# A change to a kernel

A Trainium2 kernel in raw Bass. Each change is traced through the code before it is run; then its result is given, and at the end why.

## The inputs

From the reference program:

~~~python
D_MODEL = 1024
BATCH = 1
SEQ = 1024
DEPTH = 1
DEC_BATCH = 8
DEC_SEQ = 4
PAST_LEN = 8192
PAGE_SIZE = 128
MLA_HEADS = 8
Q_RANK = 384
KV_RANK = 256
NOPE_DIM = 64
ROPE_DIM = 32
V_DIM = 64
ROPE_THETA = 10000.0
SOFTMAX_SCALE = (NOPE_DIM + ROPE_DIM) ** -0.5
Q_BLOCK = 128
RWKV_HEADS = 8
RWKV_HEAD = 64
RWKV_DIM = RWKV_HEADS * RWKV_HEAD
W_LORA = 64
A_LORA = 64
G_LORA = 128
SHIFT_DIM = 3 * RWKV_DIM + W_LORA + A_LORA + G_LORA
GN_EPS = 64e-5
IN_DIM = Q_RANK + KV_RANK + ROPE_DIM + SHIFT_DIM + 2 * D_MODEL
IN_SPLITS = (Q_RANK, Q_RANK + KV_RANK, Q_RANK + KV_RANK + ROPE_DIM, Q_RANK + KV_RANK + ROPE_DIM + SHIFT_DIM)
RWKV_SPLITS = (RWKV_DIM, 2 * RWKV_DIM, 3 * RWKV_DIM, 3 * RWKV_DIM + W_LORA, 3 * RWKV_DIM + W_LORA + A_LORA)
FFN_DIM = 2816
PLE_DIM = 256
NORM_EPS = 1e-6
kernel_name = "mla_rwkv7_gated_macaron_decode_step"
~~~

The reference program's inputs, by name, type and shape:

~~~text
x_prompt: float32 [1, 1024, 1024]
x_sample: float32 [8, 4, 1024]
p_prompt: float32 [1, 1, 1024, 256]
p_sample: float32 [1, 8, 4, 256]
cache_ckv: float32 [1, 640, 128, 256]
cache_kpe: float32 [1, 640, 128, 32]
state_wkv: float32 [1, 8, 8, 64, 64]
state_shift: float32 [1, 8, 1792]
page_table: int32 [8, 64]
ffn1_pre_g: float32 [1, 1024]
ffn1_wg: float32 [1, 1024, 2816]
ffn1_wu: float32 [1, 1024, 2816]
ffn1_wd: float32 [1, 2816, 1024]
ffn1_post_g: float32 [1, 1024]
mix_pre_g: float32 [1, 1024]
w_in: float32 [1, 1024, 4512]
q_norm_g: float32 [1, 384]
w_uq: float32 [1, 384, 768]
kv_norm_g: float32 [1, 256]
w_uk: float32 [1, 256, 8, 64]
w_uv: float32 [1, 256, 8, 64]
w_oa: float32 [1, 512, 1024]
rwkv_mu: float32 [1, 1792]
rwkv_w0: float32 [1, 512]
rwkv_w_up: float32 [1, 64, 512]
rwkv_a0: float32 [1, 512]
rwkv_a_up: float32 [1, 64, 512]
rwkv_g_up: float32 [1, 128, 512]
rwkv_k_k: float32 [1, 512]
rwkv_k_a: float32 [1, 512]
rwkv_r_k: float32 [1, 8, 64]
rwkv_ln_w: float32 [1, 512]
rwkv_ln_b: float32 [1, 512]
w_ob: float32 [1, 512, 1024]
w_out: float32 [1, 1024, 1024]
mix_post_g: float32 [1, 1024]
ffn2_pre_g: float32 [1, 1024]
ffn2_wg: float32 [1, 1024, 2816]
ffn2_wu: float32 [1, 1024, 2816]
ffn2_wd: float32 [1, 2816, 1024]
ffn2_post_g: float32 [1, 1024]
ple_pre_g: float32 [1, 1024]
w_ple_gate: float32 [1, 1024, 1024]
w_ple_proj: float32 [1, 256, 1024]
ple_post_g: float32 [1, 1024]
~~~

## The kernel

This version passes the check below. Parts that the changes do not touch are left out, as marked.

~~~python
from contextlib import ExitStack
import numpy as np
import concourse.bass as bass
from concourse import mybir
F32 = mybir.dt.float32
F32R = mybir.dt.float32r
I32 = mybir.dt.int32
ALU = mybir.AluOpType
ACT = mybir.ActivationFunctionType
AX = mybir.AxisListType
P = 128
D_MODEL, SEQ, DEC_BATCH, DEC_SEQ = 1024, 1024, 8, 4
# ... lines 13 to 19 left out
MLA_HEADS, Q_RANK, KV_RANK, NOPE, ROPE, V_DIM = 8, 384, 256, 64, 32, 64
# ... lines 21 to 88 left out
class Norm:
# ... lines 90 to 99 left out
    def act_squares(self, act, x):
        if self.summed:
            return
        for c in range(self.chunks):
            if c == 0:
                act.activation(self.total[:, 0:T], x[:, 0, :], ACT.Square).then_inc(self.sq_ready, 1)
                continue
# ... lines 107 to 130 left out
    def dve_diag(self, dve):
# ... lines 132 to 134 left out
        for a, b in self.SPANS:
            t0, t1 = a // P, -(-b // P)
            shape = [P, t1 - t0, P]
            dve.tensor_tensor(self.diag[:, t0:t1, :],
                              self.env.ident[:, :].rearrange("p (a n) -> p a n", a=1).broadcast_to(shape),
                              self.rs[:, t0:t1].rearrange("p (n a) -> p n a", a=1).broadcast_to(shape),
# ... lines 141 to 161 left out
def gain_split(nc, act, dve, x, g, hi, lo, hi_ready, lo_ready, first_weights, x_in=None):
    for c in range(x.shape[1]):
# ... lines 164 to 169 left out
        if dve is not None:
            dve.wait_ge(hi_ready, c + 1)
            dve.scalar_tensor_tensor(out=lo[:, c, :], in0=x[:, c, :], scalar=g[:, c:c + 1],
                                     in1=hi[:, c, :], op0=ALU.mult, op1=ALU.subtract).then_inc(lo_ready, 1)
def ffn_phase(nc, env, name, x, g_col, wgu, wd, buf, x_src=None, reading=None):
    NS = NF // 2
    LOOP_FROM, LOOP_TO = 3, NS - 1
    with Phase(nc) as ctx:
# ... lines 178 to 186 left out
        after = NextNorm(nc, ctx, name, buf)
# ... lines 188 to 238 left out
        def _(sp):
# ... lines 240 to 247 left out
            def step(s, sv):
                for u in units(s)[1 if sv == 0 else 0:]:
                    load(s, sv, u)
            steps(sp, step)
# ... lines 252 to 260 left out
        def _(act):
# ... lines 262 to 273 left out
            def step(s, sv):
# ... lines 275 to 295 left out
            for s in range(LOOP_FROM):
                step(s, s)
            with act.Fori(0, (LOOP_TO - LOOP_FROM + 1) // 2 - 1) as i:
                for k in range(2):
                    step(i * 2 + (LOOP_FROM + k), LOOP_FROM + k)
            for s in range(LOOP_TO - 1, NS + 1):
                step(s, s)
        @block.vector
        def _(dve):
# ... lines 305 to 340 left out
            def step(s, sv):
# ... lines 342 to 377 left out
            for s in range(LOOP_FROM):
                step(s, s)
            with dve.Fori(0, (LOOP_TO - LOOP_FROM + 1) // 2 - 1) as i:
                for k in range(2):
                    step(i * 2 + (LOOP_FROM + k), LOOP_FROM + k)
            for s in range(LOOP_TO - 1, NS + 1):
                step(s, s)
# ... lines 385 to 388 left out
        def _(pe):
# ... lines 390 to 402 left out
            def step(s, sv):
# ... lines 404 to 423 left out
            steps(pe, step)
class Units:
    def __init__(self, nc, ctx, name, src, cols, per=1):
# ... lines 427 to 432 left out
        self.raw, self.hi, self.lo = sb("raw", F32), sb("hi", F32R), sb("lo", F32R)
# ... lines 434 to 445 left out
    def split_lo(self, dve, i, k):
        dve.wait_ge(self.hi_done, i * 2 + (k + 1))
        dve.tensor_tensor(self.lo[:, k % 2, :], self.raw[:, k % 2, :], self.hi[:, k % 2, :],
# ... lines 449 to 451 left out
    def product(self, pe, out, k, first, chunks, x_hi, x_lo, tokens, x_ready=None):
        for c in range(chunks):
            if x_ready is not None:
                pe.wait_ge(x_ready, c + 1)
            w = slice((first + c) * P, (first + c + 1) * P)
            mm = mm3(pe, out, self.hi[:, k % 2, w], self.lo[:, k % 2, w],
# ... lines 458 to 546 left out
def residual_phase(nc, env, name, x, g_col, coef, res, h_out, buf, stored, summed, last=False):
    with Phase(nc) as ctx:
# ... lines 549 to 577 left out
        def add_old(eng, c, done):
            eng.wait_ge(scaled, c + 1)
            eng.tensor_tensor(x[:, c, :], x[:, c, :], old[:, c, :], ALU.add).then_inc(done, 1)
# ... lines 581 to 600 left out
def pairs(eng, first, last, body):
    for k in range(2):
        body(first, k)
    with eng.Fori(first + 1, last) as i:
# ... lines 605 to 610 left out
def merge_phase(nc, env, x, oa_dram, yb_dram, proj, w_units):
    HC, NI = KC // 2, KC // 2
    with Phase(nc) as ctx:
# ... lines 614 to 632 left out
        def _(sp):
# ... lines 634 to 636 left out
            def step(i, k):
# ... lines 638 to 646 left out
            pairs(sp, 0, NI, step)
# ... lines 648 to 735 left out
        after = NextNorm(nc, ctx, "pl", buf)
# ... lines 737 to 998 left out
def prompt_attention_phase(nc, env, q_t, k_t, v, mask, oa_dram):
    H, NB = MLA_HEADS, SEQ // P
    with Phase(nc) as ctx:
# ... lines 1002 to 1086 left out
        def _(dve):
# ... lines 1088 to 1099 left out
            def normalise(qb):
# ... lines 1101 to 1105 left out
                dve.tensor_tensor(o_tok[:, qb % 2, :].rearrange("p (h v) -> p h v", h=H),
                                  ps_o[:, :].rearrange("p (h v) -> p h v", h=H),
                                  rinv[:, qb, :].rearrange("p (h a) -> p h a", a=1).broadcast_to([P, H, V_DIM]),
# ... lines 1109 to 1146 left out
def sample_attention_phase(nc, env, q_lat, q_pe, cache, page_table, row_number, same_query, new_rows, new_cols,
# ... lines 1148 to 1159 left out
    with Phase(nc) as ctx:
# ... lines 1161 to 1229 left out
        def _(sp):
            for m in range(QUAD):
                sp.dma_start(row_no[m * ROWS:(m + 1) * ROWS, :], row_number[0:ROWS, :]).then_inc(consts_in, 16)
            for dst, src in ((table[:, :], page_table.broadcast_to([P, NB * N_PAGES])),
# ... lines 1234 to 1283 left out
        def _(act):
# ... lines 1285 to 1292 left out
            def body(n, j):
                for t in range(NS):
# ... lines 1295 to 1301 left out
                    if not has_group(n - 1):
                        continue
# ... lines 1304 to 1321 left out
        def _(dve):
# ... lines 1323 to 1329 left out
            dve.tensor_tensor(own_s[0:NQ, :, :], ps_m[0:NQ, 0:T_DEC].rearrange("p (b n) -> p b n", b=NB),
                              mask[:, :].rearrange("p (a n) -> p a n", a=1).broadcast_to([NQ, NB, DEC_SEQ]),
# ... lines 1332 to 1343 left out
            def softmax(n, j, t):
# ... lines 1345 to 1358 left out
                if t == 1:
# ... lines 1360 to 1364 left out
                    dve.tensor_copy(top4[:, :, :], top[:, :].rearrange("p (a n) -> p a n", a=1)
                                    .broadcast_to([1, QUAD, NQ])).then_inc(max4, 1)
# ... lines 1367 to 1399 left out
            dve.tensor_tensor(acc[:, :, :], acc[:, :, :], inv[:, :].rearrange("p (n a) -> p n a", a=1)
                              .broadcast_to([P, NB, KV_RANK]), ALU.mult).then_inc(scaled, 1)
# ... lines 1402 to 1405 left out
            for half in range(2):
                r = slice(half * V_DIM, (half + 1) * V_DIM)
                ins = dve.tensor_copy(o_t[r, :, :], ps_s[r, half, 0:4 * T_DEC].rearrange("p (c t) -> p c t", c=4))
# ... lines 1409 to 1564 left out
                .then_inc(last_in, 16)
            sp.wait_ge(last_in, 16)
            sp.dma_start(new_shift, last[:, :, :]).then_inc(stored, 16)
            sp.wait_ge(stored, 16)
        @block.vector
        def _(dve):
            for n in range(2):
                dve.memset(padded[:, n, 0:1], 0.0).then_inc(zeroed, 1)
            dve.wait_ge(zeroed, 2)
            dve.wait_ge(loaded, 16 * 7)
            shift_mix(nc, dve, dve, padded[:, 0, :], diff, lw, mu[:, 0:1], (diffed, mixed), 0)
            shift_mix(nc, dve, dve, padded[:, 1, :], diff, lg, mu[:, 1:2], (diffed, mixed), 1)
        @block.scalar
        def _(act):
            act.wait_ge(mixed, 2)
            act.activation(lw[0:64, :], lw[0:64, :], ACT.Tanh).then_inc(acted, 1)
            act.wait_ge(mixed, 4)
            act.activation(lg[:, :], lg[:, :], ACT.Sigmoid).then_inc(acted, 1)
def rwkv_phase(nc, env, masks, lw, lg, proj, shift, params, lora_w, not_start, state_in, yb_dram,
               wkv_prompt, wkv_sample):
    LEVELS, GT, BANKS, HB = 4, 3, 7, P // 2
    HALVES = [slice(0, HB), slice(HB, P)]
    HEADS = [slice(0, 64), slice(64, P)]
    NI, GC = NPAIR * GT, GT * P
    WIDTH = [GC, GC, 2 * P + T_DEC]
    SAMPLE = 2 * P
    with Phase(nc) as ctx:
        def sb(n, shape):
            return ctx.enter_context(nc.sbuf_tensor(f"rw_{n}", shape, F32))
        def sem(n):
            return ctx.enter_context(nc.semaphore(f"rw_{n}"))
        starts, lora, par = sb("starts", [P, T]), sb("lora", [P, 3, RWKV_DIM]), sb("par", [P, NPAIR, N_PAR])
        padded = sb("padded", [P, GT, 3, 1 + GC])
        k, r, kk, kk2 = (sb(n, [P, GC]) for n in ("k", "r", "kk", "kk2"))
        sg, cum, e_r, to_end = (sb(n, [P, GC]) for n in ("sg", "cum", "e_r", "to_end"))
        a_in, gate, rk = sb("a_in", [P, GC]), sb("gate", [P, GC]), sb("rk", [P, GC])
        ar = sb("ar", [P, GT, GT, 2, P])
        bt, kt, bh, kh, v = (sb(n, [P, GT, GC]) for n in ("bt", "kt", "bh", "kh", "v"))
        g_out, bonus = sb("g_out", [P, 4, GC]), sb("bonus", [P, 4, GC])
        e_c = sb("e_c", [P, GT, 16])
        y, y_sq, y_inv = sb("y", [P, 2, GC]), sb("y_sq", [P, GC]), sb("y_inv", [P, GC])
        tok = sb("tok", [P, GT, 5, P])
        prod = sb("prod", [P, GT, 2, 4, HB])
        xx = sb("xx", [P, GT, 4, HB])
        step = sb("step", [P, GT, 2, HB])
        gh = sb("gh", [P, GT, 2, P])
        rg, y_in = sb("rg", [P, GT, P]), sb("y_in", [P, GT, P])
        b_exp, k_exp = sb("b_exp", [P, 16, P]), sb("k_exp", [P, 16, P])
        decay, trans, add = (sb(n, [P, 16, 64]) for n in ("decay", "trans", "add"))
        s, s_none = sb("s", [P, 2, 64]), sb("s_none", [P, 64])
        s0, s1 = sb("s0", [P, DEC_BATCH, 64]), sb("s1", [P, DEC_BATCH, 64])
        ps = ctx.enter_context(nc.psum_tensor("rw_ps", [P, 8, 512], F32))
        consts_in, zeroed, s0_in = sem("consts_in"), sem("zeroed"), sem("s0_in")
        loaded = [sem(f"loaded{g}") for g in range(GT)]
        done, by_act, by_dve = sem("done"), sem("by_act"), sem("by_dve")
        expanded, seeded, decayed, rg_done = (sem(n) for n in ("expanded", "seeded", "decayed", "rg_done"))
        k_diffed, k_mixed, r_diffed, r_mixed, v_diffed, v_mixed = (sem(n) for n in
            ("k_diffed", "k_mixed", "r_diffed", "r_mixed", "v_diffed", "v_mixed"))
        kk_done, squared, logged, rooted = (sem(n) for n in ("kk_done", "squared", "logged", "rooted"))
        scanned, ended, cum_read, exped = sem("scanned"), sem("ended"), sem("cum_read"), sem("exped")
        gate_done, kp_done, rk_done, kn_done, bb_done, a_ready = (sem(n) for n in
            ("gate_done", "kp_done", "rk_done", "kn_done", "bb_done", "a_ready"))
        kh_done, bh_done = sem("kh_done"), sem("bh_done")
        y_squared, y_rooted, y_scaled, affine, with_bonus, gated = (sem(n) for n in
            ("y_squared", "y_rooted", "y_scaled", "affine", "with_bonus", "gated"))
        y_stored = [sem("y_stored0"), sem("y_stored1")]
        s_stored = sem("s_stored")
        block = ctx.enter_context(nc.Block())
        strict4, level_mask, chunk_mask, seeds, ident_half = masks
        def halves(t):
            return 1 if t % NTILE == NTILE - 1 else 2
        def halves_to(t):
            return 2 * (t + 1) - (t + 1) // NTILE
        def pieces_to(i):
            return i + 1 + (i + 1) // GT
        def tiles_of(i):
            return range(i * GT, (i + 1) * GT)
        def start_of(i):
            g = tiles_of(i)
            first = [("turn", t, 0) for t in g]
# ... lines 1645 to 1651 stand in the diff
            rest = [("rgy", t, a) for t in g for a in range(halves(t))]
            return rest + [("trans", t, 0) for t in g] + [("add", t, 0) for t in g]
        def chain_of(i):
            chain = []
            for t in tiles_of(i):
                n = 1 if t % NTILE == NTILE - 1 else P // CHUNK
                chain += [("chain", t, c) for c in range(n)] + [("y", t, 0)]
            return chain
        AHEAD = ("w", "a", "mix_k", "scan", "g", "sq", "mix_r", "norm", "exp", "mix_v", "root", "kp", "kt", "rksum",
                 "ar_r", "kn", "ar_a")
        AFTER = ("mean", "ysq", "var", "yroot", "yscale", "ygate")
        def ahead_of(i):
            return [(kind, i, 0) for kind in AHEAD] if i < NI else []
        def after_of(i):
            return [(kind, i, 0) for kind in AFTER] if 0 <= i < NI else []
        def spread_of(i):
            return [("spread", t, 0) for t in tiles_of(i)]
        def merged(x, more):
            out = []
            for n, item in enumerate(x):
                out += [item] + more[n * len(more) // len(x):(n + 1) * len(more) // len(x)]
            return out
        jobs = ahead_of(0)
        for i in range(NI):
            beside = merged(ahead_of(i + 1), after_of(i - 2)) if i + 1 < NI else after_of(i - 2)
            now = merged(start_of(i), chain_of(i - 1)) if i else start_of(i)
            jobs += merged(now, spread_of(i) + beside) + rest_of(i)
        jobs += merged(chain_of(NI - 1), after_of(NI - 2)) + after_of(NI - 1)
        NO_PE = ("mix_k", "scan", "sq", "mix_r", "exp", "mix_v", "root", "kp", "kt", "ar_r", "kn", "ar_a", "ysq",
                 "yroot", "yscale", "ygate", "spread", "seed")
        pe_jobs = [job for job in jobs if job[0] not in NO_PE]
        index = {job: n for n, job in enumerate(pe_jobs)}
        turns = [job for job in pe_jobs if job[0] != "y"]
        bank_of = {job: m % BANKS for m, job in enumerate(turns)}
        before = {job: turns[m - BANKS] if m >= BANKS else None for m, job in enumerate(turns)}
        bank_of.update({job: BANKS for job in pe_jobs if job[0] == "y"})
        by = {"turn": by_act, "nv": by_act, "rgy": by_act, "add": by_act, "gh": by_act, "w": by_act, "a": by_act, "g": by_act,
              "var": by_act}
        out_by = {job: by.get(job[0], by_dve) for job in pe_jobs}
        emptied, counts = {}, {by_act.num: 0, by_dve.num: 0}
        for job in pe_jobs:
            counts[out_by[job].num] += 1
            emptied[job] = counts[out_by[job].num]
        def wait_out(eng, job):
            eng.wait_ge(out_by[job], emptied[job])
        def wait_done(eng, job):
            eng.wait_ge(done, index[job] + 1)
        def own(t):
            return t % GT
        def slot(t):
            return t // GT % GT
        def chunks(t):
            return DEC_BATCH if t % NTILE == NTILE - 1 else P // CHUNK
        def place(i):
            g = i % GT
            return i // GT, g, WIDTH[g], slice(g * GC, g * GC + WIDTH[g])
        def pieces(g, n, x):
            if g < GT - 1:
                return [(padded[:, g, n, 1:1 + GC], padded[:, g, n, 0:GC], x[:, 0:GC])]
            tail = padded[:, g, n, SAMPLE + 1:SAMPLE + 1 + DEC_BATCH * (DEC_SEQ + 1)]\
                .rearrange("p (b t) -> p b t", t=DEC_SEQ + 1)
            return [(padded[:, g, n, 1:1 + SAMPLE], padded[:, g, n, 0:SAMPLE], x[:, 0:SAMPLE]),
                    (tail[:, :, 1:], tail[:, :, 0:DEC_SEQ],
                     x[:, SAMPLE:SAMPLE + T_DEC].rearrange("p (b t) -> p b t", t=DEC_SEQ))]
        def by_tile(g, x, dst):
            if g < GT - 1:
                return [(ar[:, g, :, dst, :], x[:, 0:GC].rearrange("p (n t) -> p n t", t=P))]
            return [(ar[:, g, 0:2, dst, :], x[:, 0:SAMPLE].rearrange("p (n t) -> p n t", t=P)),
                    (ar[:, g, 2, dst, 0:T_DEC], x[:, SAMPLE:SAMPLE + T_DEC])]
        LOADS = [16, 16, 16 * 7]
        @block.sync
        def _(sp):
            def load(i):
                p, g, _, _ = place(i)
                if i >= GT:
                    sp.wait_ge(k_mixed, pieces_to(i - GT))
                    sp.wait_ge(r_mixed, pieces_to(i - GT))
                    sp.wait_ge(v_mixed, pieces_to(i - GT))
                units = proj[U_RW + p:U_RW + p + 9:4]
                if g == 0:
# ... lines 1732 to 1777 left out
        def _(pool):
# ... lines 1779 to 1785 left out
            pool.tensor_copy(seeds[:, 0, 0:HB:2], ident_half[:, 1:HB:2]).then_inc(zeroed, 1)
            for kind, i, _ in jobs:
                if kind == "scan":
# ... lines 1789 to 1792 left out
                    for lo, hi, c in [(0, GC, CHUNK)] if g < GT - 1 else [(0, SAMPLE, CHUNK), (SAMPLE, w, DEC_SEQ)]:
                        x = cum[:, lo:hi].rearrange("p (n t) -> p n t", t=c)
                        ins = pool.tensor_tensor(to_end[:, lo:hi].rearrange("p (n t) -> p n t", t=c),
                                                 x[:, :, c - 1:c].broadcast_to([P, (hi - lo) // c, c]), x,
# ... lines 1797 to 1826 left out
                elif kind == "spread":
# ... lines 1828 to 1832 left out
                    for dst, col in ((b_exp, 2), (k_exp, 3)):
                        pool.tensor_tensor(dst[:, 4 * o:4 * o + n, :],
                                           tok[:, o, col:col + 1, :].broadcast_to([P, n, P]),
                                           m.rearrange("p (n a) -> p n a", a=1).broadcast_to([P, n, P]),
# ... lines 1837 to 1841 left out
                    pool.tensor_tensor(decay[:, 4 * o:4 * o + n, :],
                                       ident_half.rearrange("p (a n) -> p a n", a=1).broadcast_to([P, n, 64]),
                                       e_c[:, slot(t), c0:c0 + n].rearrange("p (n a) -> p n a", a=1)
                                       .broadcast_to([P, n, 64]), ALU.mult).then_inc(decayed, 1)
        @block.scalar
        def _(act):
            act.wait_ge(consts_in, 16 * 5)
            for job in jobs:
                kind, i, _ = job
# ... lines 1851 to 1887 left out
                if kind in NO_PE or out_by[job] is not by_act:
                    continue
                bank = ps[:, bank_of[job], :]
                wait_done(act, job)
                if kind in ("w", "a", "g", "var"):
# ... lines 1893 to 1909 left out
                    continue
# ... lines 1911 to 1918 left out
                elif kind == "rgy":
                    half = job[2]
                    if t >= GT:
                        wait_out(act, ("y", t - GT, 0))
                    act.wait_ge(rg_done, halves_to(t - 1) + half + 1)
                    dst, src = y_in[:, o, HALVES[half]], bank[:, HB:P]
# ... lines 1925 to 1935 left out
        def _(dve):
# ... lines 1937 to 1940 left out
                dve.wait_ge(loaded[g], LOADS[g] * (p + 1))
                if n < 2:
                    for cur, prev, out in pieces(g, n, x):
                        dve.tensor_tensor(out, prev, cur, ALU.subtract).then_inc(diffed, 1)
                dve.wait_ge(diffed, pieces_to(i))
                for cur, prev, out in pieces(g, n, x):
                    dve.scalar_tensor_tensor(out=out, in0=out, scalar=par[:, p, PAR_MU + n:PAR_MU + n + 1], in1=cur,
                                             op0=ALU.mult, op1=ALU.add).then_inc(mixed, 1)
            for job in jobs:
                kind, i, a = job
                if kind == "seed":
                    o = own(i)
                    wait_out(dve, ("products", i, 1))
                    dve.tensor_tensor(xx[:, o, :, :], xx[:, o, :, :],
                                      ident_half.rearrange("p (a n) -> p a n", a=1).broadcast_to([P, 4, HB]),
                                      ALU.add).then_inc(seeded, 1)
                    continue
                if kind in NO_PE:
                    p, g, w, cols = place(i)
                    if kind == "mix_k":
                        wait(dve, kh_done, i)
                        wait(dve, a_ready, i)
                        mix(i, 1, k[:, :], k_diffed, k_mixed)
                        dve.wait_ge(k_mixed, pieces_to(i))
                        dve.tensor_scalar(kk[:, 0:w], k[:, 0:w], par[:, p, PAR_KK:PAR_KK + 1], None, ALU.mult)\
                            .then_inc(kk_done, 1)
                    elif kind == "scan":
                        wait_out(dve, ("w", i, 0))
                        dve.tensor_tensor_scan(cum[:, 0:w], starts[:, cols], sg[:, 0:w], 0.0, ALU.mult, ALU.add)\
                            .then_inc(scanned, 1)
                    elif kind == "mix_r":
                        mix(i, 0, r[:, :], r_diffed, r_mixed)
                    elif kind == "mix_v":
                        mix(i, 2, v[:, g, :], v_diffed, v_mixed)
                    elif kind == "kp":
                        wait_out(dve, ("a", i, 0))
                        dve.tensor_scalar(gate[:, 0:w], a_in[:, 0:w], -1.0, par[:, p, PAR_KA:PAR_KA + 1],
                                          ALU.add, ALU.mult).then_inc(gate_done, 1)
                        dve.wait_ge(gate_done, i + 1)
                        dve.scalar_tensor_tensor(out=k[:, 0:w], in0=gate[:, 0:w], scalar=1.0, in1=k[:, 0:w],
                                                 op0=ALU.add, op1=ALU.mult).then_inc(kp_done, 1)
                    elif kind == "kt":
                        dve.wait_ge(kp_done, i + 1)
                        dve.wait_ge(exped, i + 1)
                        dve.wait_ge(r_mixed, pieces_to(i))
                        dve.tensor_tensor(kt[:, g, 0:w], k[:, 0:w], cum[:, 0:w], ALU.mult)
                        dve.scalar_tensor_tensor(out=rk[:, 0:w], in0=r[:, 0:w], scalar=par[:, p, PAR_RK:PAR_RK + 1],
                                                 in1=k[:, 0:w], op0=ALU.mult, op1=ALU.mult).then_inc(rk_done, 1)
                    elif kind == "ar_r":
                        for (out, x), (_, e) in zip(by_tile(g, r, 1), by_tile(g, e_r, 1)):
                            dve.tensor_tensor(out, x, e, ALU.mult)
                    elif kind == "kn":
                        dve.wait_ge(rooted, i + 1)
                        dve.tensor_tensor(kk[:, 0:w], kk[:, 0:w], kk2[:, 0:w], ALU.mult).then_inc(kn_done, 1)
                        dve.wait_ge(kn_done, i + 1)
                        dve.tensor_tensor(a_in[:, 0:w], kk[:, 0:w], a_in[:, 0:w], ALU.mult).then_inc(bb_done, 1)
                    elif kind == "ar_a":
                        for (out, x), (_, e) in zip(by_tile(g, kk, 0), by_tile(g, sg, 0)):
                            dve.scalar_tensor_tensor(out=out, in0=x, scalar=-1.0, in1=e, op0=ALU.mult, op1=ALU.mult)
                        dve.wait_ge(bb_done, i + 1)
                        dve.tensor_tensor(bt[:, g, 0:w], a_in[:, 0:w], cum[:, 0:w], ALU.mult).then_inc(a_ready, 1)
                    elif kind == "yscale":
                        dve.wait_ge(y_rooted, i + 1)
                        dve.tensor_tensor(y[:, i % 2, 0:w], y[:, i % 2, 0:w], y_inv[:, 0:w], ALU.mult)\
                            .then_inc(y_scaled, 1)
                    continue
                bank = ps[:, bank_of[job], :]
                if kind in ("norm", "rksum", "mean"):
                    _, g, w, _ = place(i)
                    wait_done(dve, job)
                    if kind == "norm":
                        dve.tensor_scalar(kk2[:, 0:w], bank[:, 0:w], 1e-24, None, ALU.max).then_inc(by_dve, 1)
                    elif kind == "rksum":
                        dve.wait_ge(v_mixed, pieces_to(i))
                        wait(dve, gated, i - 3)
                        dve.tensor_tensor(bonus[:, i % 4, 0:w], bank[:, 0:w], v[:, g, 0:w], ALU.mult)\
                            .then_inc(by_dve, 1)
                    else:
                        dve.scalar_tensor_tensor(out=y[:, i % 2, 0:w], in0=bank[:, 0:w], scalar=-1.0 / 64,
                                                 in1=y[:, i % 2, 0:w], op0=ALU.mult, op1=ALU.add).then_inc(by_dve, 1)
# ... lines 2021 to 2029 stand in the diff
                    dve.tensor_tensor(prod[:, o, a, :, :], bank[:, HB:5 * HB].rearrange("p (m n) -> p m n", m=4),
# ... lines 2031 to 2045 stand in the diff
                    dve.tensor_tensor(rg[:, o, HALVES[a]], bank[:, 0:HB], ar[:, slot(t), o, 1, HALVES[a]], ALU.add)\
                        .then_inc(rg_done, 1)
                elif kind == "trans":
                    n = chunks(t)
                    m = slice(4 * o, 4 * o + n)
                    if t >= GT:
                        wait_done(dve, ("y", t - GT, 0))
                    dve.wait_ge(decayed, t + 1)
                    dve.tensor_tensor(trans[:, m, :], bank[:, 0:n * 64].rearrange("p (a n) -> p a n", a=n),
                                      decay[:, m, :], ALU.add).then_inc(by_dve, 1)
                elif kind == "chain":
                    if a == 0:
                        wait_out(dve, ("add", t, 0))
                    if lt < NTILE - 1:
                        c = lt * (P // CHUNK) + a
                        if c == 1 and t >= NTILE:
                            dve.wait_ge(s_stored, 32 * (t // NTILE))
                        dve.tensor_tensor(s[:, (c + 1) % 2, :], bank[:, 0:64], add[:, 4 * o + a, :], ALU.add)\
                            .then_inc(by_dve, 1)
                    else:
                        dve.tensor_tensor(s1[:, :, :], bank.rearrange("p (a n) -> p a n", n=64),
                                          add[:, 4 * o:4 * o + DEC_BATCH, :], ALU.add).then_inc(by_dve, 1)
                else:
                    w = P if lt < NTILE - 1 else T_DEC
                    wait(dve, y_stored[i % 2], 16 * (i // 2))
                    wait_out(dve, ("rgy", t, halves(t) - 1))
                    dve.tensor_tensor(y[:, i % 2, o * P:o * P + w], bank[:, 0:w], y_in[:, o, 0:w], ALU.add)\
                        .then_inc(by_dve, 1)
        @block.tensor
        def _(pe):
            pe.wait_ge(consts_in, 16 * 5)
            def y_part(t, a):
                bank = ps[:, BANKS, :]
                o, lt = own(t), t % NTILE
                if lt < NTILE - 1:
                    c = lt * (P // CHUNK) + a
                    q = slice(a * CHUNK, (a + 1) * CHUNK)
                    old = s[:, c % 2, :] if c > 0 else s_none[:, :]
                else:
                    q, old = slice(a * DEC_SEQ, (a + 1) * DEC_SEQ), s0[:, a, :]
                for rows in HEADS:
                    mm = pe.matmul(bank[rows, q], old[rows, :], rg[rows, o, q], start=True, stop=True)
                return mm
            for job in pe_jobs:
                kind, i, a = job
                bank = ps[:, bank_of[job], :]
                if kind != "y" and before[job] is not None:
                    wait_out(pe, before[job])
                if kind in ("w", "a", "g", "norm", "rksum", "mean", "var"):
                    p, _, w, cols = place(i)
                    of = slice(p * P, (p + 1) * P)
                    if kind == "w":
                        mm = pe.matmul(bank[:, 0:w], lora[0:64, 0, of], lw[0:64, cols], start=True, stop=True)
                    elif kind == "a":
                        mm = pe.matmul(bank[:, 0:w], lora[64:P, 1, of], lw[64:P, cols], start=True, stop=True)
                    elif kind == "g":
                        mm = pe.matmul(bank[:, 0:w], lora[:, 2, of], lg[:, cols], start=True, stop=True)
                    else:
                        if kind == "norm":
                            pe.wait_ge(squared, i + 1)
                            x = kk2[:, 0:w]
                        elif kind == "rksum":
                            pe.wait_ge(rk_done, i + 1)
                            x = rk[:, 0:w]
                        elif kind == "mean":
                            wait_out(pe, ("y", i * GT + GT - 1, 0))
                            x = y[:, i % 2, 0:w]
                        else:
                            pe.wait_ge(y_squared, i + 1)
                            x = y_sq[:, 0:w]
# ... lines 2116 to 2121 stand in the diff
                    if o == 0:
                        pe.wait_ge(a_ready, t // GT + 1)
                        pe.wait_ge(kh_done, t // GT + 1)
                        pe.wait_ge(bh_done, t // GT + 1)
                        pe.wait_ge(v_mixed, pieces_to(t // GT))
                        pe.wait_ge(zeroed, 10)
                    for m, x in enumerate((ar[:, g, o, 0, :], v[:, g, cols], bh[:, g, cols], kh[:, g, cols])):
                        mm = pe.transpose(bank[:, m * P:(m + 1) * P], x, env.ident[:, :])
                elif kind == "products":
                    rows = HEADS[a]
                    for half in HALVES:
                        tokens = slice(o * P + half.start, o * P + half.stop)
                        pe.matmul(bank[half, 0:HB], ar[rows, g, o, 0, half], bt[rows, g, tokens],
                                  start=True, stop=True)
                    for m, x in enumerate((bt, kt)):
                        for half in HALVES:
# ... lines 2138 to 2162 stand in the diff
                        for half in HALVES:
                            mm = pe.matmul(bank[half, of], prod[half, o, h, 2, :], tok[half, o, 1, of],
# ... lines 2165 to 2171 stand in the diff
                                           tok[half, o, 0:5:4, of], start=True, stop=True)
                elif kind == "rgy":
                    half = HALVES[a]
                    wait_out(pe, ("gh", t, 0))
                    for h, of in enumerate(HEADS):
                        pe.matmul(bank[of, 0:HB], gh[half, o, 0, of], prod[half, o, h, 1, :], start=True, stop=True)
                    for h, of in enumerate(HEADS):
                        pe.matmul(bank[of, HB:P], gh[half, o, 1, of], prod[half, o, h, 1, :],
                                  start=True, stop=False)
                    for h, of in enumerate(HEADS):
                        mm = pe.matmul(bank[of, HB:P], tok[half, o, 1, of], prod[half, o, h, 3, :],
                                       start=False, stop=True)
                elif kind == "trans":
                    n = chunks(t)
                    pe.wait_ge(expanded, 2 * (t + 1))
                    for of in HEADS:
                        mm = pe.matmul(bank[of, 0:n * 64], gh[:, o, 0, of], b_exp[:, 4 * o:4 * o + n, of],
                                       start=True, stop=True)
                elif kind == "add":
                    for c in range(chunks(t)):
                        q, m = slice(c * 64, (c + 1) * 64), 4 * o + c
                        for of in HEADS:
                            pe.matmul(bank[of, q], b_exp[:, m, of], gh[:, o, 1, of], start=True, stop=False)
                        for of in HEADS:
                            mm = pe.matmul(bank[of, q], k_exp[:, m, of], tok[:, o, 1, of], start=False, stop=True)
                elif kind == "chain":
                    if a == 0:
                        pe.wait_ge(rg_done, halves_to(t))
                        wait_out(pe, ("trans", t, 0))
                        if t > 0:
                            wait_out(pe, ("y", t - 1, 0))
                    if lt < NTILE - 1:
                        c = lt * (P // CHUNK) + a
                        if c > 0:
                            wait_out(pe, ("chain", t, a - 1) if a else ("chain", t - 1, P // CHUNK - 1))
                        old = s[:, c % 2, :] if c > 0 else s_none[:, :]
                        for of in HEADS:
                            mm = pe.matmul(bank[of, 0:64], trans[of, 4 * o + a, :], old[of, :], start=True, stop=True)
                        mm.then_inc(done, 1)
                        if a < P // CHUNK - 1:
                            y_part(t, a)
                        continue
                    pe.wait_ge(s0_in, 16 * (t // NTILE + 1))
                    for c in range(DEC_BATCH):
                        for of in HEADS:
                            mm = pe.matmul(bank[of, c * 64:(c + 1) * 64], trans[of, 4 * o + c, :], s0[of, c, :],
                                           start=True, stop=True)
                    mm.then_inc(done, 1)
                    continue
                else:
                    for c in ([P // CHUNK - 1] if lt < NTILE - 1 else range(DEC_BATCH)):
                        mm = y_part(t, c)
                mm.then_inc(done, 1)
def load_constants(nc, copies):
    with Phase(nc) as ctx:
        constants_in = ctx.enter_context(nc.semaphore("constants_in"))
        block = ctx.enter_context(nc.Block())
        @block.sync
        def _(sp):
            for dst, src in copies:
                sp.dma_start(dst, src).then_inc(constants_in, 16)
            sp.wait_ge(constants_in, 16 * len(copies))
class Env:
    pass
GAINS = ("ffn1_pre_g", "ffn1_post_g", "mix_pre_g", "mix_post_g",
         "ffn2_pre_g", "ffn2_post_g", "ple_pre_g", "ple_post_g")
def build(nc, a, o):
    def scratch(name, shape):
        return nc.dram_tensor(name, shape, F32, kind="Internal").ap()
    proj = scratch("proj", [N_IN, P, T])
    h1, h2, h3 = (scratch(n, [P, KC, T]) for n in ("h1", "h2", "h3"))
    oa_dram, yb_dram = scratch("oa", [P, 4, T]), scratch("yb", [P, NPAIR, T])
    new_rows, new_cols = scratch("new_rows", [T_DEC, LAT]), scratch("new_cols", [LAT, T_DEC])
    with ExitStack() as kept:
        def sb(n, shape, ctx=kept):
            return ctx.enter_context(nc.sbuf_tensor("c_" + n, shape, F32))
        env = Env()
        env.ident, env.ones, env.block_ones = sb("ident", [P, P]), sb("ones", [P, P]), sb("block_ones", [P, P])
        env.eps, env.gn_eps = sb("eps", [P, 1]), sb("gn_eps", [P, 1])
        env.pool_pages = [kept.enter_context(nc.semaphore(f"pool_pages{r}")) for r in range(4)]
# ... lines 2252 to 2308 left out
def _constants():
# ... lines 2310 to 2339 left out
    out = dict(ident=ident, same_query=(i[:, None] % T_DEC == i[None, :] % T_DEC), row_number=i[:, None], ones=np.ones((P, P)), block_ones=same_head, eps=np.full((P, 1), NORM_EPS),
               gn_eps=np.full((P, 1), GN_EPS), cos_sin=cos_sin, rot=rot, causal=causal, new_mask=new_mask,
               strict=strict, level=level, seed=seed, in_chunk=in_chunk,
               not_start=np.broadcast_to(start[None, :], (P, T)))
    return {k: v.astype(np.float32) for k, v in out.items()}
def _lay_out(w):
# ... lines 2346 to 2356 left out
    first = Q_RANK + KV_RANK
    kpe = np.zeros((D_MODEL, P), np.float32)
    kpe[:, NOPE:QK] = w_in[:, first:first + ROPE]
    a["w_in_units"] = np.concatenate([_columns(w_in[:, first + ROPE:]), _columns(w_in[:, :first]), _columns(kpe)])
# ... lines 2361 to 2405 left out
~~~

## The check

Each version is built for the chip and then run in the instruction-level simulator with its race detector on. The run must end, and the outputs must be finite and agree with the reference within bounds. A version can fail by a data race, a semaphore race, a deadlock, NaN or inf, wrong values, a read of memory that it has not written, or a refusal by the build. The simulator fills memory that was never written with NaN and refuses most reads of bytes that still belong to an earlier tile.

## Change 1, to the kernel above

~~~diff
--- before.py
+++ after.py
@@ -1645,7 +1645,7 @@
             first += [("products", t, h) for t in g for h in range(2)]
             first += [("seed", t, 0) for t in g]
             for lv in range(LEVELS):
-                first += [("off", t, lv) for t in g] + [("grow", t, lv) for t in g]
+                first += [("off", i, lv)] + ([("grow", i, lv)] if lv < LEVELS - 1 else []) + [("grow_t", i, lv)]
             return first + [("nv", t, 0) for t in g] + [("gh", t, 0) for t in g]
         def rest_of(i):
             g = tiles_of(i)
@@ -2021,9 +2021,21 @@
                     continue
                 if out_by[job] is by_act and kind != "rgy":
                     continue
+                wait_done(dve, job)
+                if kind in ("off", "grow", "grow_t"):
+                    three = bank[:, 0:GT * P].rearrange("p (t n) -> p t n", t=GT)
+                    if kind == "off":
+                        dve.tensor_tensor(step[:, :, :, :].rearrange("p t h n -> p (t h) n"),
+                                          bank[:, 0:GT * P].rearrange("p (m n) -> p m n", n=HB),
+                                          level_mask(a).rearrange("p (h n) -> p h n", h=1)
+                                          .broadcast_to([P, 2 * GT, HB]), ALU.mult).then_inc(by_dve, 1)
+                    else:
+                        lo = 2 if kind == "grow_t" else 0
+                        x = xx[:, :, lo:lo + 2, :].rearrange("p t m n -> p t (m n)")
+                        dve.tensor_tensor(x, x, three, ALU.add).then_inc(by_dve, 1)
+                    continue
                 t, o, lt = i, own(i), i % NTILE
                 i = t // GT
-                wait_done(dve, job)
                 if kind == "products":
                     if t >= GT:
                         wait_done(dve, ("rgy", t - GT, halves(t - GT) - 1))
@@ -2031,15 +2043,6 @@
                                       strict4(t), ALU.mult)
                     dve.tensor_tensor(xx[:, o, a:a + 3:2, :], bank[:, 0:2 * HB].rearrange("p (m n) -> p m n", m=2),
                                       seeds, ALU.mult).then_inc(by_dve, 1)
-                elif kind == "off":
-                    dve.tensor_tensor(step[:, o, :, :], bank[:, 0:2 * HB].rearrange("p (h n) -> p h n", h=2),
-                                      level_mask(a).rearrange("p (h n) -> p h n", h=1).broadcast_to([P, 2, HB]),
-                                      ALU.mult).then_inc(by_dve, 1)
-                elif kind == "grow":
-                    lo = 2 if a == LEVELS - 1 else 0
-                    dve.tensor_tensor(xx[:, o, lo:4, :], xx[:, o, lo:4, :],
-                                      bank[:, lo * HB:4 * HB].rearrange("p (m n) -> p m n", n=HB), ALU.add)\
-                        .then_inc(by_dve, 1)
                 elif kind == "rgy":
                     if t >= GT:
                         wait_done(dve, ("y", t - GT, 0))
@@ -2116,6 +2119,26 @@
                         mm = pe.matmul(bank[:, 0:w], env.block_ones[:, :], x, start=True, stop=True)
                     mm.then_inc(done, 1)
                     continue
+                if kind in ("off", "grow", "grow_t"):
+                    if kind == "off" and a == 0:
+                        pe.wait_ge(seeded, GT * (i + 1))
+                    elif kind == "off":
+                        wait_out(pe, ("grow_t", i, a - 1))
+                        wait_out(pe, ("grow", i, a - 1))
+                    else:
+                        wait_out(pe, ("off", i, a))
+                    for n in range(2 * GT):
+                        o, h = n // 2, n % 2
+                        for half in HALVES:
+                            q = bank[half, n * HB:(n + 1) * HB]
+                            if kind == "off":
+                                mm = pe.matmul(q, prod[half, o, h, 0, :], xx[half, o, h, :], start=True, stop=True)
+                            elif kind == "grow":
+                                mm = pe.matmul(q, xx[half, o, 2 + h, :], step[half, o, h, :], start=True, stop=True)
+                            else:
+                                mm = pe.matmul(q, step[half, o, h, :], xx[half, o, 2 + h, :], start=True, stop=True)
+                    mm.then_inc(done, 1)
+                    continue
                 t, o, lt, g = i, own(i), i % NTILE, slot(i)
                 cols = slice(o * P, (o + 1) * P)
                 if kind == "turn":
@@ -2138,25 +2161,6 @@
                             tokens = slice(o * P + half.start, o * P + half.stop)
                             mm = pe.matmul(bank[half, HB + m * P:HB + (m + 1) * P], x[rows, g, tokens],
                                            ar[rows, g, o, :, half], start=True, stop=True)
-                elif kind == "off":
-                    if a == 0:
-                        pe.wait_ge(seeded, t + 1)
-                    else:
-                        wait_out(pe, ("grow", t, a - 1))
-                    for h in range(2):
-                        for half in HALVES:
-                            mm = pe.matmul(bank[half, h * HB:(h + 1) * HB], prod[half, o, h, 0, :],
-                                           xx[half, o, h, :], start=True, stop=True)
-                elif kind == "grow":
-                    wait_out(pe, ("off", t, a))
-                    for h in range(2):
-                        if a < LEVELS - 1:
-                            for half in HALVES:
-                                pe.matmul(bank[half, h * HB:(h + 1) * HB], xx[half, o, 2 + h, :],
-                                          step[half, o, h, :], start=True, stop=True)
-                        for half in HALVES:
-                            mm = pe.matmul(bank[half, (2 + h) * HB:(3 + h) * HB], step[half, o, h, :],
-                                           xx[half, o, 2 + h, :], start=True, stop=True)
                 elif kind == "nv":
                     wait_out(pe, ("turn", t, 0))
                     for h, of in enumerate(HEADS):
@@ -2165,7 +2169,7 @@
                                            start=True, stop=True)
                 elif kind == "gh":
                     wait_out(pe, ("nv", t, 0))
-                    wait_out(pe, ("grow", t, LEVELS - 1))
+                    wait_out(pe, ("grow_t", t // GT, LEVELS - 1))
                     for h, of in enumerate(HEADS):
                         for half in HALVES:
                             mm = pe.matmul(bank[half, h * P:(h + 1) * P], xx[half, o, 2 + h, :],
~~~

### Trace

1. The hunks in order.
   - Job list: per level, `("off", t, lv)` and `("grow", t, lv)` for three tiles become one `("off", i, lv)`, one `("grow", i, lv)` when lv < 3, and one `("grow_t", i, lv)`, where i is the group.
   - DVE: `wait_done` moves up, and a group branch reads columns 0:384 of a bank. It writes `step`, `xx[:, :, 0:2]` or `xx[:, :, 2:4]`, and gives one `by_dve` increment per job.
   - DVE: the per-tile `off` and `grow` branches go.
   - PE: a group branch runs 12 matmuls per job with one `done` increment. It waits on `seeded`, `off`, `grow` and `grow_t`.
   - PE: the per-tile branches go.
   - PE `gh`: waits on `("grow_t", t // GT, LEVELS - 1)`.

2. Job names and counts. For group i, `start_of` gives 3 turn, 6 products, 3 seed, 4 off, 3 grow, 4 grow_t, 3 nv and 3 gh, which is 29 jobs. Are the keys unique? The kinds off, grow and grow_t now carry only i, each once per level, so `index` and `emptied` hold distinct keys. None of the three is in `NO_PE`, and none is in `by`, so `out_by` is `by_dve`. ACT skips them at `out_by[job] is not by_act`. The pool's printed branches are scan and spread. Does any wait name a missing job? `off` at a = 1, 2, 3 waits on grow 0, 1, 2, which all exist; grow 3 is never named in printed lines. Omitted ACT and pool lines might name an old key, and nothing can be said of those.

3. Counters. Each PE group job reaches `mm.then_inc(done, 1)` once and continues. Each DVE branch has one `then_inc(by_dve, 1)`. The tables count one per job in the same order, so later waits stay aligned. Does the moved `wait_done` change other kinds? The ACT-only kinds have already continued above it, and the rest waited before their branch anyway.

4. Shapes and bank size. The largest n is 5, so the last write covers columns 320:384, within the 512 fp32 columns of one bank. `three` is [P, 3, 128]. `xx` is [P, 3, 4, 64]; a pair of m entries is 2 × 64 contiguous elements, so the merge "(m n)" is exact and gives [P, 3, 128] with tile step 256. `step` becomes [P, 6, 64], with contiguous tile and head strides, against six 64-column blocks and a mask broadcast to [P, 6, 64]. Each DVE instruction has one PSUM input and one SBUF input, starting at partition 0, which is legal.

5. Values. n = 2·o + h puts tile o, head h in columns n·64. The DVE reads index (t h) for `step`, and t with (h n) for `xx[:, t, lo + h]`; these agree. The products are the old ones: off is prod.T @ xx, grow is xx[2+h].T @ step, and grow_t is step.T @ xx[2+h]. At level 3 the old code also added only entries 2 and 3. Could a changed xx spoil the second product? The DVE's grow changes entries 0:2, while PE grow_t reads 2:4, still the old values, as in the old single job.

6. `off` at a = 0, group 0. The PE waits for `seeded` ≥ 3. Each seed adds one after `wait_out(dve, ("products", i, 1))`, so 3 means that all three tiles have both product halves and the identity added. For group 5 the value is 18, again all tiles through 17. `prod` entries were written by DVE instructions ahead of the counted products instruction, an order the kept code relies on unchanged. The first read is covered.

7. `off` at a = 1. Reads are `xx[:, :, 0:2]`, last written by DVE grow 0. `wait_out` on grow_t 0, the later count, and then grow 0 cover it. The DVE writes `step` after `done` for off 1. PE matmuls complete in program order, and grow 0 and grow_t 0 precede off 1, so the old `step` has been read. The first off of the next group follows grow_t 3 in the same order.

8. Read and write around grow at level a. DVE grow writes 0:2; its PE readers, off a, are earlier than grow a on PE, and `wait_done` covers them. DVE grow_t writes 2:4; the readers are PE grow a and grow_t a, both done by then.

9. Same-engine hazards on DVE. The Trainium skill (VectorE) says that the drain does not make a same-engine read after write safe, so completion must be seen. DVE grow a reads its sum from grow a-1. The DVE waits for PE grow a, which waited for off a's output, whose PE part waited for grow and grow_t a-1. That chain returns the completion to DVE. At a = 0 it runs through `seeded`. For grow_t a the same chain covers entries 2:4.

10. `gh`. t // GT is the group, the awaited job is the last grow_t, and `nv` is also waited for. gh reads `xx[half, o, 2 + h, :]`, final by then. The next group's products wait on `("rgy", t - GT, ...)` done, later on PE than gh, so `xx` and `prod` are free. `step` has no other printed user.

11. PSUM use. A job at position m waits until m − 7 is emptied. All six blocks of a group share one bank, written only by PE until `done`, then read by DVE until `by_dve`; PE meanwhile has other banks. Could the first_mm clearing hurt? Every new matmul is start and stop at once, so nothing accumulates in the bank. The lower row tile writes partitions 0:64 and the upper 64:128. The Trainium skill (PSUM) puts collisions per bank and quadrant, and these are different quadrants.

12. Does the shorter list move a job ahead of its source? For i = 0, `now` has 29 items and the beside list 3 + 17 = 20, so the spreads land after items 2, 3 and 5, each after its turn. For a middle group, 29 start jobs merge with 15 chain jobs into 44, against 26 others. The order begins turn, turn, chain, turn, and the spreads come after items 2, 4 and 6. Tile 2's turn is item 4, before spread 1 and spread 2. With a sample chain there are 48 items and spreads only come later. For the last group, beside is 9 over the list, later still.

13. Deadlock. Every new wait names a job earlier in the common list: off on seeds and the previous level, grow and grow_t on off, gh on grow_t. PE, DVE, ACT and the pool each walk that list in order. `chain_of(i - 1)` still ends before `rest_of(i)`, so rgy waits on y of t − 3 are met, and trans or add of group i−1 precede their chains. The order of `ahead_of` against `after_of` is untouched. No cycle appears.

14. Stale sample data. For the sample tile, both halves were already processed in full by off and grow, and the new branch does the same from the same `prod` and `xx`. The bank columns read, 0:384 on all partitions, are all written by the job's 12 matmuls.

15. Weighing. No printed line yields a fault. The riskiest new access is the group-wide DVE overwrite of `step`, closed by `wait_done(dve, job)` on the off job together with PE order; next is the read-modify-write of `xx`. What remains is an unseen line naming an old key. The forecast is a pass.

Verdict before the run: it passes the check (chance of passing: 90 in 100).

### Result

The version passed the check. It also gave the right result on a Trainium2 chip.

## Why change 1 passed

A near version failed with a data race:

~~~text
RaceCondition: Single-core race (core 0)
WRITE(rw_xx) without proper synchronization with prior op READ(rw_xx) which is PE instruction #11436, but this WRITE is only synchronized with PE instructions through #11435.
Prior Instruction I-15622 :  PE Matmult wait:S[rw_by_dve]>=9 out=[dt.float32@rw_ps_set+2560:[[4096, 64], [1, 64]]] in=[dt.float32@rw_step_set:[[384, 64], [1, 64]], dt.float32@rw_xx_set+128:[[768, 64], [1, 64]]] start_tensor_calc=True stop_tensor_calc=True tile_size=(64, 64) tile_position=(0, 0) 
[cut]
~~~

From that version to this one:

~~~diff
--- before.py
+++ after.py
@@ -1646,5 +1646,5 @@
             first += [("seed", t, 0) for t in g]
             for lv in range(LEVELS):
-                first += [("off", i, lv), ("grow_t", i, lv)] + ([("grow", i, lv)] if lv < LEVELS - 1 else [])
+                first += [("off", i, lv)] + ([("grow", i, lv)] if lv < LEVELS - 1 else []) + [("grow_t", i, lv)]
             return first + [("nv", t, 0) for t in g] + [("gh", t, 0) for t in g]
         def rest_of(i):
~~~

The easiest place to break is entries 2:4 of `xx`. Two PE jobs of one level read them: grow with `pe.matmul(q, xx[half, o, 2 + h, :], step[half, o, h, :], ...)` and grow_t with the operands swapped. Within the levels, only the DVE grow_t add writes them, after `wait_done(dve, job)` for its own job alone. That count covers PE work up to grow_t, so grow must stand earlier on PE. The line `[("off", i, lv)] + ([("grow", i, lv)] if lv < LEVELS - 1 else []) + [("grow_t", i, lv)]` puts it there; by the Trainium skill (TensorE), matmuls start and complete in order.

The near version lists grow_t first. Its message names a PE read of `rw_xx_set+128`, which is entry 2 of tile 0, waiting for `rw_by_dve` ≥ 9. Nine is the count of group 0's first off: norm, rksum, six products, off. The output at 2560 is bank 5. In that version off, grow_t and grow take turns 17, 18 and 19, hence banks 3, 4 and 5, so the read is grow's first matmul, #11436. Synchronization through #11435 fits grow_t's last matmul. The writer is likely the DVE grow_t add of that level. The rule comes from code and message together. The DVE grow add touches only 0:2, so it may overlap PE's grow_t.

The trace in hindsight. The forecast was right. Step 8 decided it: for DVE grow_t, "the readers are PE grow a and grow_t a, both done by then". That holds because grow stands first in the job list, which step 8 did not say and step 15 did not rank as the riskiest access.

Step 12 is false on the sample chain: "there are 48 items" should be 29 + 12 = 41, since that chain is 5 + 5 + 2. "Spreads only come later" is false too: they follow items 2, 4 and 5, against 2, 4 and 6 in a middle group. The three turns still come first.

Step 2 left old keys in unprinted lines open; the build and the pass settle that. Step 6 leaned on DVE completion order for `prod`; the simulator raised nothing there.

To carry over. When one job is split into two that read the same operand and one consumer overwrites it in place after waiting only for its own job, check that the other reader stands earlier on the producing engine.
